# A change to a kernel

A Trainium2 kernel in raw Bass. Each change is traced through the code before it is run; then its result is given, and at the end why.

## The inputs

From the reference program:

~~~python
D_MODEL = 1024
BATCH = 1
SEQ = 128
DEPTH = 1
DEC_BATCH = 1
DEC_SEQ = 1024
PAST_LEN = 256
GRID_W = 64
D_MIX = D_MODEL
POOL_W = D_MIX // 2
POOL_WINDOWS = (2, 4, 8, 16)
N_POOL_GROUPS = 4
POOL_GROUP_DIM = POOL_W // N_POOL_GROUPS
MLSTM_W = D_MIX - POOL_W
MLSTM_HEADS = 4
MLSTM_HEAD_DIM = MLSTM_W // MLSTM_HEADS
QK_CONV_W = 3
CHUNK = 64
D_FF = 2816
N_GATE_COLS = 4 * MLSTM_HEADS
IN_COLS = POOL_W + 4 * MLSTM_W + N_GATE_COLS
ALPHA = (2.0 * DEPTH) ** 0.25
BETA = (8.0 * DEPTH) ** -0.25
LN_EPS = 1e-5
kernel_name = 'hybrid_pool_mlstm_diffusion_step'
_drawn_inputs = setup_inputs
def setup_inputs(seed: int = 0) -> dict:
    key = jax.random.key(seed)
    ks = jax.random.split(key, 26)
    f32 = jnp.float32
    def nrm(k, shape, s):
        return jax.random.normal(k, shape, f32) * s
    H, DH = MLSTM_HEADS, MLSTM_HEAD_DIM
    gate_base = jnp.array([0.0, 3.0, 0.0, 3.0], f32)[None, :, None]
    return {
        'x_prompt': nrm(ks[0], (BATCH, SEQ, D_MODEL), 1.0),
        'x_sample': nrm(ks[1], (DEC_BATCH, DEC_SEQ, D_MODEL), 1.0),
        'c': nrm(ks[2], (DEC_BATCH, D_MODEL), 1.0),
        'state_C': nrm(ks[3], (DEC_BATCH, DEPTH, 2, H, DH, DH), DH ** -0.5),
        'state_n': nrm(ks[4], (DEC_BATCH, DEPTH, 2, H, DH), 0.5),
        'state_m': nrm(ks[5], (DEC_BATCH, DEPTH, 2, H), 1.0),
        'c_ctx': nrm(ks[6], (D_MODEL,), 1.0),
        'w_ada': nrm(ks[7], (DEPTH, D_MODEL, 6 * D_MODEL), D_MODEL ** -0.5),
        'b_ada': nrm(ks[8], (DEPTH, 6 * D_MODEL), 0.02),
        'w_in': nrm(ks[9], (DEPTH, D_MODEL, IN_COLS), D_MODEL ** -0.5),
        'b_gates': (gate_base + nrm(ks[10], (DEPTH, 4, H), 0.5)).reshape(DEPTH, N_GATE_COLS),
        'w_qk_conv': nrm(ks[11], (DEPTH, QK_CONV_W, 2 * MLSTM_W), QK_CONV_W ** -0.5),
        'hn_g': 1.0 + nrm(ks[12], (DEPTH, MLSTM_W), 0.05),
        'w_pool': nrm(ks[13], (DEPTH, N_POOL_GROUPS, POOL_GROUP_DIM, POOL_GROUP_DIM), POOL_GROUP_DIM ** -0.5),
        'pool_scale': 1.0 + nrm(ks[14], (DEPTH, POOL_W), 0.05),
        'w_out': nrm(ks[15], (DEPTH, D_MIX, D_MODEL), BETA * D_MIX ** -0.5),
        'ln1_g': 1.0 + nrm(ks[16], (DEPTH, D_MODEL), 0.05),
        'ln1_b': nrm(ks[17], (DEPTH, D_MODEL), 0.02),
        'w_up': nrm(ks[18], (DEPTH, D_MODEL, 2 * D_FF), D_MODEL ** -0.5),
        'w_dw': nrm(ks[19], (DEPTH, 3, 3, D_FF), 1.0 / 3.0),
        'b_dw': nrm(ks[20], (DEPTH, D_FF), 0.02),
        'w_down': nrm(ks[21], (DEPTH, D_FF, D_MODEL), BETA * D_FF ** -0.5),
        'ln2_g': 1.0 + nrm(ks[22], (DEPTH, D_MODEL), 0.05),
        'ln2_b': nrm(ks[23], (DEPTH, D_MODEL), 0.02),
    }
def setup_inputs(seed=0):
    import zlib
    import numpy as np
    out = dict(_drawn_inputs(seed))
    spreads = {}
    factors = {'state_C': 8.0,
     'state_n': 8.0,
     'state_m': 8.0,
     'hn_g': 8.0,
     'pool_scale': 4.685,
     'ln1_b': 2.748,
     'b_dw': 8.0,
     'ln2_b': 2.913}
    for name, (base, spread) in spreads.items():
        noise = np.random.default_rng([zlib.crc32(name.encode()), seed]).standard_normal(out[name].shape)
        drawn = base * np.exp(spread * noise) if base else spread * noise
        out[name] = __import__('jax').numpy.asarray(drawn.astype(out[name].dtype))
    for name, factor in factors.items():
        out[name] = (out[name] * factor).astype(out[name].dtype)
    return out
~~~

## The kernel

This version passes the check below. Parts that the changes do not touch are left out, as marked.

~~~python
import concourse.bass as bass
from concourse import mybir
import numpy as np
from contextlib import ExitStack
F32 = mybir.dt.float32
F32R = mybir.dt.float32r
ALU = mybir.AluOpType
ACT = mybir.ActivationFunctionType
P = 128
DM = 1024
KT = DM // P
LAT, CTX = 1024, 128
T = LAT + CTX
NT = T // P
LT = NT - 1
GN = 384
NG = T // GN
GT = GN // P
H = 4
# ... lines 20 to 22 left out
FT = FF // P
NGATE = 16
ALPHA = 2.0 ** 0.25
EPS = 1e-5
QK_SCALE = float(P) ** -0.5
# ... lines 28 to 33 stand in the diff
U_UP = U_OUT + NG * KT * 2
U_DOWN = U_UP + FT * 4
U_END = U_DOWN + NG * FT * 2
V_C, V_CC, V_BADA, V_HN, V_PS, V_CONV, V_BDW, NV = 0, 8, 16, 64, 68, 72, 96, 118
A_SH1, A_SC1, A_G1, A_SH2, A_SC2, A_G2 = (KT * i for i in range(6))
AC = 256
N_ADA1 = 2 * DM // AC
N_ADA = 6 * DM // AC
# ... lines 42 to 55 left out
LATE_JOBS = (("pool", 3, 1), ("pool", 3, 2))
def layer(nc, x_prompt, x_sample, c, state_C, state_n, state_m, c_ctx, w_ada, b_ada, w_in, b_gates,
          w_qk_conv, hn_g, w_pool, pool_scale, w_out, ln1_g, ln1_b, w_up, w_dw, b_dw, w_down,
          ln2_g, ln2_b, inv_count, y_prompt, y_sample, new_C, new_n, new_m, scan_rows, gate_rows, pool_out, x1_rows):
    with ExitStack() as stack, nc.allow_non_contiguous_dma(reason="normaliser column of the state, stabiliser rows"):
# ... lines 61 to 70 left out
        whi = place("whi", [P, 2, UC], dt=F32R)
        wlo = place("wlo", [P, 2, UC], dt=F32R)
        ident = place("ident", [P, P])
        colv = place("colv", [P, NV])
# ... lines 75 to 92 left out
        qk = place("qk", [P, 2 * H, T], qk_at)
# ... lines 94 to 149 left out
        yt = place("yt", [P, 4, DM])
        tb = place("tb", [P, DM])
        lnrows = place("lnrows", [P, 2, DM])
        h2hi = place("h2hi", [P, KT, T], dt=F32R)
        h2lo = place("h2lo", [P, KT, T], dt=F32R)
        gs = place("gs", [P, T])
# ... lines 156 to 158 left out
        hm2 = place("hm2", [P, KT, P])
# ... lines 160 to 165 left out
        zt = place("zt", [P, 4, DM])
        zb = place("zb", [P, DM])
        grows2 = place("grows2", [P, 2, DM])
        lnrows2 = place("lnrows2", [P, 2, DM])
        assert top[0] <= hm2_at
        ps = stack.enter_context(nc.psum_tensor("ps", [P, 8, 512], F32))
        raw_in = [sem(f"raw_in{b}") for b in range(RAWN)]
        whi_ready, wlo_dve, wlo_pool, pe_unit = sem("whi_ready"), sem("wlo_dve"), sem("wlo_pool"), sem("pe_unit")
# ... lines 174 to 179 left out
        arow_ready, pe_adaT, graw_ready = sem("arow_ready"), sem("pe_adaT"), sem("graw_ready")
# ... lines 181 to 192 left out
        pool_y, pe_v, v_ready, pe_pool, po_ready = sem("pool_y"), sem("pe_v"), sem("v_ready"), sem("pe_pool"), sem("po_ready")
# ... lines 194 to 208 left out
        pe_out, out_used, t_added = sem("pe_out"), sem("out_used"), sem("t_added")
        g_mult = sem("g_mult")
        lvar, lrstd, lnorm, x1_ready = sem("lvar"), sem("lrstd"), sem("lnorm"), sem("x1_ready")
        y_out = [sem(f"y_out{b}") for b in range(4)]
        tb_ready, pe_yT, hm2_act, h2hi_ready, h2lo_ready = (sem("tb_ready"), sem("pe_yT"), sem("hm2_act"),
            sem("h2hi_ready"), sem("h2lo_ready"))
        g_out, conv_step, conv_ready, gelu_ready, u_ready = (sem("g_out"), sem("conv_step"), sem("conv_ready"),
            sem("gelu_ready"), sem("u_ready"))
        ushi_ready, uslo_ready = sem("ushi_ready"), sem("uslo_ready")
        ln2_in = sem("ln2_in")
        down_used, z_ready = sem("down_used"), sem("z_ready")
        def chain(engine, semaphore):
            count = [0]
            def link(ins):
                count[0] += 1
                ins.then_inc(semaphore, 1)
                engine.wait_ge(semaphore, count[0])
# ... lines 226 to 234 left out
        def grp(g):
            return slice(g * GN, (g + 1) * GN)
        def chunk(t):
            return slice(t * P, (t + 1) * P)
        def scan_chunks(s):
            return (s, LT - 1 - s) if s < LT else (LT, LT)
        def row0(d, ck):
            return DIR * d + ck
# ... lines 243 to 249 stand in the diff
            return (2 * GT * g + i + 6) % 8
        def lo_ready(n):
            pool_mix, pool_up, dve_down = U_OUT - U_LO, (U_OUT + U_UP) // 2 - U_LO, (U_UP - U_OUT) // 2 + U_LO
            if n < U_LO:
# ... lines 254 to 256 left out
            if n < U_UP:
                return (wlo_pool, pool_mix + (n - U_OUT) // 2 + 1) if n % 2 else (wlo_dve, U_LO + (n - U_OUT) // 2 + 1)
            if n < U_DOWN:
                return wlo_pool, pool_up + n - U_UP + 1
            return (wlo_pool, pool_up + U_DOWN - U_UP + (n - U_DOWN) // 2 + 1) if n % 2 else (
                wlo_dve, dve_down + (n - U_DOWN) // 2 + 1)
        def wait_lo(eng, n):
            eng.wait_ge(*lo_ready(n))
# ... lines 265 to 274 left out
        def _(sp):
            for src, r in ((c.rearrange("a (r f) -> (a r) f", f=P), V_C),
# ... lines 277 to 282 left out
                sp.dma_start(rowsv[r:r + src.shape[0], :], src).then_inc(rows_in, 16)
# ... lines 284 to 328 left out
            po_n = 0
            def spill_pool():
                nonlocal po_n
                g, r = po_n // 3, po_n % 3
                sp.wait_ge(pohi_ready, po_n + 1)
                sp.dma_start(pool_out[0, :, g, grp(r)], pohi[:, :].bitcast(F32)).then_inc(pohi_out, 16)
                sp.wait_ge(polo_ready, po_n + 1)
                sp.dma_start(pool_out[1, :, g, grp(r)], polo[:, :].bitcast(F32)).then_inc(polo_out, 16)
                po_n += 1
            for n in range(2 * NPROJ):
# ... lines 339 to 352 left out
                if n >= 23:
                    spill_pool()
            def scan_load(s):
# ... lines 356 to 359 left out
                                 ).then_inc(dm_in[s % 2][d], 16)
                if s < LT:
                    for d in both:
                        if s >= 1:
# ... lines 364 to 369 stand in the diff
            sp.wait_ge(pool_y, 4)
            scan_load(0)
            for d in both:
                sp.dma_start(Cs[:, d, :, 0:P], state_C[0, 0, d].rearrange("h k v -> k h v")).then_inc(cs_in, 16)
                sp.dma_start(Cs[:, d, :, P:P + 1],
                             state_n[0, 0, d].rearrange("h (k a) -> k h a", a=1)).then_inc(cs_in, 16)
            while po_n < 12:
                spill_pool()
            sp.wait_ge(growT_ready, 1)
            sp.dma_start(gate_rows.rearrange("g r f -> r g f"), growT[:, :, :]).then_inc(gate_out, 16)
            for s in range(NSTEP):
                if s + 1 < NSTEP:
                    scan_load(s + 1)
                if 2 * NPROJ + s + RAWN < U_OUT:
                    load_proj(2 * NPROJ + s + RAWN)
# ... lines 385 to 396 left out
            def load_x(t):
# ... lines 398 to 400 left out
                sp.dma_start(yt[:, t % 4, :], x_rows(x_sample, x_prompt, t)).then_inc(y_in[t % 4], 16)
            def store_x1(t):
                sp.wait_ge(x1_ready, t + 1)
                sp.dma_start(x1_rows[t], yt[:, t % 4, :]).then_inc(y_out[t % 4], 16)
# ... lines 405 to 408 left out
            for n in range(U_OUT + RAWN, U_UP):
                g, r = divmod(n - U_OUT, 2 * KT)
                if n in (U_OUT + 5, U_OUT + 6):
# ... lines 412 to 415 left out
                    sp.dma_start(lnrows[:, row, :], vector[0].partition_broadcast(P)).then_inc(ln_in, 16)
# ... lines 417 to 421 left out
                if n == U_OUT + 12:
                    sp.wait_ge(mixlo_ready, NG)
# ... lines 424 to 440 left out
            def load_up(i, col):
                for q in range(4):
                    if i is None:
                        wait_raw_free(sp, U_UP + q)
# ... lines 445 to 466 left out
            sp.wait_ge(pe_unit, U_DOWN)
            load_gate_rows(grows2, 1, grows_in)
            sp.dma_start(lnrows2[:, 0, :], ln2_g[0].partition_broadcast(P)).then_inc(ln2_in, 16)
            sp.dma_start(lnrows2[:, 1, :], ln2_b[0].partition_broadcast(P)).then_inc(ln2_in, 16)
            for b in range(4):
                sp.wait_ge(y_out[b], 16 * times(b))
            for t in range(GT):
                sp.dma_start(zt[:, t % 4, :], x1_rows[t]).then_inc(y_in[t % 4], 16)
# ... lines 475 to 500 left out
        def _(pe):
            mm = nc.tensor.matmul
# ... lines 503 to 518 left out
            def ada_transposes(j):
                pe.wait_ge(arow_ready, j + 1)
                for b in range(AC // P):
                    blk = j * AC // P + b
                    last = nc.tensor.transpose(ps[:, 6, 2 * blk:2 * blk + 2], arow[:, j % 2, b * P:(b + 1) * P],
                                               ident[0:2, 0:2])
                return last
# ... lines 526 to 541 left out
            ada_transposes(N_ADA1 - 1).then_inc(pe_adaT, 1)
# ... lines 543 to 564 left out
            def gate_transposes():
                pe.wait_ge(graw_ready, NG)
# ... lines 567 to 570 left out
            def proj_group(n, bank, g):
                for k in range(KT // 2):
                    kk = (n % 2) * KT // 2 + k
# ... lines 574 to 578 left out
            def misc_job(job):
                kind = job[0]
                if kind == "gT":
                    pe.wait_ge(gates_ready, 1)
                    nc.tensor.transpose(ps[:, 7, 0:P], gi[:, :], ident[:, :])
                    nc.tensor.transpose(ps[:, 7, P:2 * P], gf[:, :], ident[:, :]).then_inc(pe_gT, 1)
                elif kind == "grow":
                    pe.wait_ge(rows_ready, 1)
                    for j in range(2):
                        last = mm(ps[0:1, 7, j * P:(j + 1) * P], gcol[:, j:j + 1], ident[:, :], start=True, stop=True)
                    last.then_inc(pe_grow, 1)
                elif kind == "mcol":
                    pe.wait_ge(mrow_ready, 1)
                    mm(ps[:, 7, 0:1], mrow[0:1, :], one11[0:1, :], start=True, stop=True).then_inc(pe_mcol, 1)
                elif kind == "tok":
                    pe.wait_ge(exps_ready, 1)
                    for j, src in enumerate((Ac, Wr, enm)):
                        nc.tensor.transpose(ps[:, 7, j * P:(j + 1) * P], src[:, :], ident[:, :])
                    mm(ps[:, 7, 3 * P:4 * P], bc(gcol[:, 4:5], [P, P]), ident[:, :], start=True, stop=True).then_inc(pe_tok, 1)
                elif kind == "v":
                    _, h, part = job
                    pe.wait_ge(tok_ready, 1)
                    pe.wait_ge(tile_out, H + h + 1)
                    if jobs_done["v"]:
                        pe.wait_ge(v_ready, jobs_done["v"] + 1)
                    for ck in range(4 * part, min(4 * part + 4, NT)):
                        last = nc.tensor.transpose(ps[:, 7, (ck % 4) * P:(ck % 4 + 1) * P], qk[:, h, chunk(ck)], ident[:, :])
                    last.then_inc(pe_v, 1)
                    jobs_done["v"] += 1
                elif kind == "pool":
                    _, g, part = job
                    pe.wait_ge(v_ready, 13)
                    pe.wait_ge(wpl_in, 16)
                    pe.wait_ge(pool_y, g + 1)
                    if jobs_done["pool"]:
                        pe.wait_ge(po_ready, jobs_done["pool"])
                    mm(ps[:, 7, 0:GN], wpl[:, g, :], qk[:, H + g, grp(part)], start=True, stop=True).then_inc(pe_pool, 1)
                    jobs_done["pool"] += 1
            for n in range(2 * NPROJ):
# ... lines 618 to 633 left out
                last.then_inc(pe_unit, 1)
                if n and n % 2 == 0:
                    if n >= 4:
                        ada_transposes(N_ADA1 + n // 2 - 2)
# ... lines 638 to 640 left out
                if n in JOBS:
                    misc_job(JOBS[n])
            def o_unit(n, g):
                if g == 0:
                    wait_lo(pe, n)
                    if n % 2 == 0:
                        pe.wait_ge(tile_out, NPROJ - 1 if n == U_C else NPROJ + (n - U_C) // 2)
# ... lines 648 to 660 stand in the diff
                                           adaT[:, a:a + KT, :].rearrange("p k w -> p (k w)"), ident[:, :])
            last.then_inc(pe_grows, 1)
            o_unit(U_C, 2)
            def scores(s, d):
                ck = scan_chunks(s)[d]
                if s == 0:
                    pe.wait_ge(silu_done, 2 * H)
                    pe.wait_ge(tile_out, NPROJ)
                else:
                    pe.wait_ge(p_ready[d], s)
                for h in range(H):
                    last = mm(ps[:, 3 + d, h * P:(h + 1) * P], qk[:, H + h, chunk(ck)], qk[:, h, chunk(ck)],
# ... lines 673 to 754 left out
                    updates(s, 0)
                for ck in done[1:]:
                    h_transposes(ck)
            updates(LT, 1)
# ... lines 759 to 765 stand in the diff
                    last = nc.tensor.transpose(ps[:, bank + k // 4, (k % 4) * P:(k % 4 + 1) * P],
                                               tb[:, k * P:(k + 1) * P], ident[:, :])
                last.then_inc(pe_yT, 1)
            pe.wait_ge(tile_out, NPROJ + H)
# ... lines 770 to 773 left out
            for g in range(NG):
                for k in range(KT):
                    for half in range(2):
# ... lines 777 to 781 left out
                        for i in range(GT):
                            bank = out_bank(g, 2 * i + half)
                            if k == 0:
                                before = 2 * GT * g + 2 * i + half - 8
                                if before >= 0:
                                    pe.wait_ge(out_used, before + 1)
# ... lines 788 to 791 left out
                            for a, b in ((mixhi, whi), (mixhi, wlo), (mixlo, whi)):
                                last = mm(ps[:, bank, :], a[:, k, chunk(g * GT + i)], b[:, n % 2, :],
                                          start=(k == 0 and a is mixhi and b is whi), stop=(k == KT - 1 and a is mixlo))
                        last.then_inc(pe_unit, 1)
                    if g == 0 and k == 1:
# ... lines 797 to 825 stand in the diff
            def down_pair(g, pair, first=False, final_pair=False):
                for q in range(4):
                    ready, count = lo_ready(U_DOWN + g * 2 * FT + q)
                    pe.wait_ge(ready, 2 * pair + count)
                    if q % 2 == 0:
                        pe.wait_ge(uslo_ready, 2 * pair + (g * FT + q // 2 + 1))
                    for i in range(GT):
                        bank = down_bank(g, 2 * i + q % 2)
                        if first and q < 2:
# ... lines 835 to 838 left out
                            elif bank == 3:
                                pe.wait_ge(u_ready, FT)
                            elif bank == 0:
                                pe.wait_ge(g_out, FT)
# ... lines 843 to 846 left out
                    last.then_inc(pe_unit, 1)
# ... lines 848 to 853 left out
        def _(act):
            link = chain(act, act_chain)
            fn = nc.scalar.activation
            def hi(n):
                raw_wait(act, n)
                if n >= 2:
                    act.wait_ge(pe_unit, n - 1)
                fn(whi[:, n % 2, :], raw[:, n % RAWN, :], ACT.Copy).then_inc(whi_ready, 1)
            act.wait_ge(rows_in, 7 * 16)
            fn(rowsv[0:V_BADA, :], rowsv[0:V_BADA, :], ACT.Silu).then_inc(rows_silu, 1)
            act.wait_ge(pe_rows, 1)
            fn(colv[:, :], ps[:, 7, 0:NV], ACT.Copy).then_inc(cols_ready, 1)
            half = NTAP * FT // 2
            for i in range(N_ADA1):
                if i == 6:
                    act.wait_ge(pe_rows, 2)
                    fn(dwc[:, :].rearrange("p (j n) -> p j n", j=2),
                       ps[:, 7, P:3 * P].rearrange("p (j n) -> p j n", j=2)[:, :, 0:half], ACT.Copy).then_inc(cols_ready, 1)
                    act.wait_ge(wg_in, 16)
                    fn(wghi[:, :, :], wgr[:, :, :], ACT.Copy).then_inc(wghi_ready, 1)
                act.wait_ge(pe_ada, i + 1)
                fn(arow[:, i % 2, :], ps[0:2, 6, ADA_AT:ADA_AT + AC], ACT.Copy).then_inc(arow_ready, 1)
            act.wait_ge(ada_a, 1)
            for t in range(NT):
# ... lines 878 to 881 left out
                for k in range(KT // 2):
                    last = fn(hm[:, t % 2, k, :], ps[:, 2 * (t % 3), k * P:(k + 1) * P], ACT.Identity,
                              scale=ada1p[:, 0, k, w:w + 1], bias=adaT[:, A_SH1 + k, w:w + 1])
# ... lines 885 to 887 left out
                fn(h1hi[:, :, chunk(t)], hm[:, t % 2, :, :], ACT.Copy).then_inc(h1hi_ready, 1)
# ... lines 889 to 891 left out
            def po_evac(j):
                act.wait_ge(pe_pool, j + 1)
                if j >= 1:
                    act.wait_ge(polo_ready, j)
                    act.wait_ge(pohi_out, 16 * j)
                g = j // 3
                fn(po[:, :], ps[:, 7, 0:GN], ACT.Copy, scale=colv[:, V_PS + g:V_PS + g + 1]).then_inc(po_ready, 1)
                act.wait_ge(po_ready, j + 1)
                fn(pohi[:, :], po[:, :], ACT.Copy).then_inc(pohi_ready, 1)
            def silu(j):
                act.wait_ge(conv_done, j + 1)
                fn(qk[:, j, :], qk[:, j, :], ACT.Silu).then_inc(silu_done, 1)
            act.wait_ge(h1lo_ready, NT)
            for n in range(2 * NPROJ):
                job = JOBS.get(n - 1, ("",))
                if job[0] == "pool":
                    po_evac(3 * job[1] + job[2])
                hi(n + 2)
                if n % 2:
                    tile = n // 2
                    act.wait_ge(pe_unit, n + 1)
                    if tile < H:
                        dst = qk[:, H + tile, :]
                    elif tile < 2 * H:
                        dst = qk[:, tile - H, :]
                    else:
                        dst = work[:, tile % 2, :]
# ... lines 919 to 926 stand in the diff
                    link(fn(Wr[:, :], lf[:, :], ACT.Exp, scale=-1.0))
                    fn(Wr[:, :], Wr[:, :], ACT.Ln, bias=1.0).then_inc(ln_ready, 1)
                if n == 7:
                    act.wait_ge(exps_in, 1)
                    fn(ai[:, :], nM[:, :], ACT.Exp, bias=gcol[:, 2:3])
                    fn(enm[:, :], enm[:, :], ACT.Exp)
                    fn(gcol[:, 4:5], gcol[:, 4:5], ACT.Exp)
# ... lines 934 to 941 stand in the diff
                act.wait_ge(d_added[d], s + 1)
                D = Dm[:, s % 2, d, :, :]
                fn(D, D, ACT.Exp).then_inc(d_exp[d], 1)
            fin = [0]
            def h_evac():
                ck = final[fin[0]][1]
                act.wait_ge(pe_hT, fin[0] + 1)
                fn(qk[:, 0:H, chunk(ck)], ps[:, h_bank(ck), :].rearrange("p (h n) -> p h n", h=H), ACT.Copy
# ... lines 950 to 953 left out
            for s in range(NSTEP):
                n = U_C + s
                if n < U_OUT:
                    if s % 2:
                        act.wait_ge(pe_unit, n + 1)
                        fn(work[:, s // 2, :].rearrange("p (g n) -> p g n", g=NG), ps[:, 0:3, 0:GN], ACT.Copy).then_inc(tile_out, 1)
# ... lines 960 to 965 left out
            act.wait_ge(tile_out, NPROJ + H)
# ... lines 967 to 969 left out
            def mix_hi(g):
                act.wait_ge(ml_ready, g + 1)
                fn(mixhi[:, H:2 * H, grp(g)], qk[:, 0:H, grp(g)], ACT.Copy).then_inc(mixhi_ready, 1)
            def modulate2(t, bank):
                act.wait_ge(pe_yT, t + 1)
                if t >= 1:
                    act.wait_ge(h2lo_ready, t)
                w = who(t)
                for k in range(KT):
                    last = fn(hm2[:, k, :], ps[:, bank + k // 4, (k % 4) * P:(k % 4 + 1) * P], ACT.Identity,
                              scale=ada1p[:, 1, k, w:w + 1], bias=adaT[:, A_SH2 + k, w:w + 1])
                last.then_inc(hm2_act, 1)
                act.wait_ge(hm2_act, t + 1)
                fn(h2hi[:, :, chunk(t)], hm2[:, :, :], ACT.Copy).then_inc(h2hi_ready, 1)
# ... lines 984 to 998 left out
            for i in range(GT):
                modulate2((NG - 1) * GT + i, out_bank(NG - 1, 2 * GT))
            def up_tile(i, first=False, last_tile=False):
                for q in range(4):
                    m = q + 2
                    act.wait_ge(raw_in[m % 4], 16 * i + 16 * (U_UP // 4 + 1 + m // 4))
# ... lines 1005 to 1013 stand in the diff
                act.wait_ge(conv_ready, 1 * i + 1)
                fn(acc[:, :], acc[:, :], ACT.Gelu_apprx_tanh, bias=taps[:, NTAP:NTAP + 1]).then_inc(gelu_ready, 1)
            up_tile(0, first=True)
            with act.Fori(1, FT - 1) as i:
                up_tile(i)
            up_tile(FT - 1, last_tile=True)
            def down_pair(g, pair, last_pair=False):
                base = U_DOWN + g * 2 * FT
                for q in range(4):
                    if not (last_pair and g == NG - 1 and q >= 2):
                        m = q + 2
                        act.wait_ge(raw_in[m % 4], 16 * pair + 16 * (base // 4 + 1 + m // 4))
                        act.wait_ge(pe_unit, 4 * pair + (base + q + 1))
                        fn(whi[:, m % 2, :], raw[:, m % 4, :], ACT.Copy).then_inc(whi_ready, 1)
                    if q % 2 == 1:
                        if last_pair:
                            if g < NG - 1:
                                fn(ushi[:, q // 2, :], u[:, q // 2, grp(g + 1)], ACT.Copy).then_inc(ushi_ready, 1)
# ... lines 1032 to 1034 left out
            for b in range(2):
                fn(ushi[:, b, :], u[:, b, grp(0)], ACT.Copy).then_inc(ushi_ready, 1)
            gelu(FT - 1)
            act.wait_ge(u_ready, FT)
# ... lines 1039 to 1044 left out
        def _(pool):
# ... lines 1046 to 1050 left out
            def sub_hi(out, full, hi_part):
                return nc.gpsimd.tensor_tensor(out, full, hi_part.bitcast(F32), ALU.subtract)
            pool.wait_ge(consts_ready, 1)
            for t in range(NT):
                pool.wait_ge(var_ready, t + 1)
                nc.gpsimd.tensor_tensor(rstd[:, t % 4, :], mv[:, t % 4, 1:2], neghalf[:, 0, :], ALU.pow).then_inc(rstd_ready, 1)
                if t == 3:
                    pool.wait_ge(wghi_ready, 1)
                    sub_hi(wglo[:, :, :], wgr[:, :, :], wghi[:, :, :]).then_inc(wglo_ready, 1)
            for t in range(NT):
                pool.wait_ge(h1hi_ready, t + 1)
                sub_hi(h1lo[:, :, chunk(t)], hm[:, t % 2, :, :], h1hi[:, :, chunk(t)]).then_inc(h1lo_ready, 1)
# ... lines 1063 to 1108 left out
            def po_lo(j):
# ... lines 1110 to 1112 left out
                sub_hi(polo[:, :], po[:, :], pohi[:, :]).then_inc(polo_ready, 1)
            def lo(n):
                pool.wait_ge(whi_ready, n + 1)
                sub_hi(wlo[:, n % 2, :], raw[:, n % RAWN, :], whi[:, n % 2, :]).then_inc(wlo_pool, 1)
            def select(s, d):
# ... lines 1118 to 1122 left out
                if s < LT:
# ... lines 1124 to 1127 left out
                    tt(Qa[:, d, :, :], Qa[:, d, :, :], qk[:, 0:H, chunk(ck)], ALU.mult).then_inc(qa_ready[d], 1)
# ... lines 1129 to 1138 left out
            for s in range(NSTEP):
# ... lines 1140 to 1142 left out
                if s == LT - 1:
                    pool.wait_ge(pohi_out, 16 * 12)
                    pool.wait_ge(polo_out, 16 * 12)
                    pool.wait_ge(pe_unit, U_OUT)
# ... lines 1147 to 1157 left out
            tt(rsh[:, fin % 2, :, :], mvh[:, fin % 2, :, 1:2], neghalf[:, :, :], ALU.pow).then_inc(hrstd_ready, 1)
            def mix_lo(g):
                pool.wait_ge(mixhi_ready, g + 1)
                sub_hi(mixlo[:, H:2 * H, grp(g)], qk[:, 0:H, grp(g)], mixhi[:, H:2 * H, grp(g)]).then_inc(mixlo_ready, 1)
# ... lines 1162 to 1167 stand in the diff
            def gain_add(buf, t, rows, count, done):
                pool.wait_ge(g_mult, count)
                tt(buf[:, t % 4, :], buf[:, t % 4, :], rows[:, 1, :], ALU.add).then_inc(done, 1)
            for g in range(NG):
                if g == 1:
                    pool.wait_ge(ln_in, 32)
                j0, t0 = 2 * GT * (g - 1), GT * (g - 1)
                for r in range(2 * KT):
                    n = U_OUT + g * 2 * KT + r + 2
                    if n % 2 or n >= U_UP:
# ... lines 1178 to 1180 left out
                    if g >= 1:
                        if r in (3, 4, 5):
                            rstd_ln(j0 + r - 3)
                        if r in (10, 12, 13):
                            rstd_ln(j0 + GT + (10, 12, 13).index(r))
                        if r in (6, 8, 10):
                            t = t0 + (r - 6) // 2
                            gain_mult(yt, t, lnrows, t + 1)
# ... lines 1189 to 1202 stand in the diff
                    pool.wait_ge(whi_ready, 4 * i + (U_UP + m + 1))
                    sub_hi(wlo[:, m % 2, :], raw[:, m % 4, :], whi[:, m % 2, :]).then_inc(wlo_pool, 1)
            with pool.Fori(0, FT - 1) as i:
                up_tile(i)
# ... lines 1207 to 1209 left out
            def down_pair(g, pair, last_pair=False):
                base = U_DOWN + g * 2 * FT
                for q in (1, 3):
                    if not (last_pair and g == NG - 1 and q >= 2):
                        m = q + 2
                        pool.wait_ge(whi_ready, 4 * pair + (base + m + 1))
                        sub_hi(wlo[:, m % 2, :], raw[:, m % 4, :], whi[:, m % 2, :]).then_inc(wlo_pool, 1)
                    if not (last_pair and g == NG - 1):
                        pool.wait_ge(ushi_ready, 2 * pair + (g * FT + 2 + q // 2 + 1))
                        src = u[:, q // 2, grp(g + 1)] if last_pair else u[:, bass.ds(2 * pair + (2 + q // 2), 1), grp(g)]
                        sub_hi(uslo[:, q // 2, :], src, ushi[:, q // 2, :]).then_inc(uslo_ready, 1)
            for b in range(2):
                pool.wait_ge(ushi_ready, b + 1)
                sub_hi(uslo[:, b, :], u[:, b, grp(0)], ushi[:, b, :]).then_inc(uslo_ready, 1)
            for g in range(NG):
                down_pair(g, 0)
                down_pair(g, 1)
                if g >= 1:
                    for i in range(GT):
                        rstd_ln(2 * NT + (g - 1) * GT + i)
# ... lines 1230 to 1234 left out
                else:
                    for i in range(GT):
                        t = (g - 1) * GT + i
                        down_pair(g, 3 + 2 * i)
                        gain_mult(zt, t, lnrows2, NT + t + 1)
                        down_pair(g, 4 + 2 * i)
                        gain_add(zt, t, lnrows2, N_GM + t + 1, z_ready)
# ... lines 1242 to 1253 stand in the diff
            v = nc.vector
            tt, tsc, stt = v.tensor_tensor, v.tensor_scalar, v.scalar_tensor_tensor
            v.memset(one11[:, :], 1.0)
            v.memset(pick[:, :, :], 0.0).then_inc(ones_ready, 1)
# ... lines 1258 to 1261 left out
            def norm_stats(buf, slot, count, ready, load, load_count):
# ... lines 1263 to 1267 left out
                tsc(mv[:, slot, 1:2], mv[:, slot, 1:2], EPS, None, ALU.add).then_inc(ready, 1)
# ... lines 1269 to 1281 left out
            dve.wait_ge(pe_adaT, 1)
            dve.wait_ge(cols_ready, 2)
            ada_evac(0, A_G1)
            tsc(ada1p[:, 0, :, :], adaT[:, A_SC1:A_SC1 + KT, :], 1.0, None, ALU.add).then_inc(ada_a, 1)
# ... lines 1286 to 1292 left out
            def lo(n):
                dve.wait_ge(whi_ready, n + 1)
                tt(wlo[:, n % 2, :], raw[:, n % RAWN, :], whi[:, n % 2, :].bitcast(F32), ALU.subtract).then_inc(wlo_dve, 1)
            def graw_evac(g):
                dve.wait_ge(pe_gate, g + 1)
                v.tensor_copy(graw[:, grp(g)], ps[0:NGATE, 7, 0:GN]).then_inc(graw_ready, 1)
# ... lines 1299 to 1313 left out
            dve.wait_ge(pe_gate, NG + 1)
            gp = ps[:, 7, 0:NT * NGATE].rearrange("p (c g) -> p g c", g=NGATE)
            for typ in range(4):
                dst = (gi, gf)[typ % 2]
# ... lines 1318 to 1322 left out
            def gate_chain1():
# ... lines 1324 to 1326 left out
                stt(lf[:, :], fr[:, :], -1.0, fr[:, :], ALU.mult, ALU.max).then_inc(f_abs, 1)
# ... lines 1328 to 1341 left out
            def gate_chain3():
# ... lines 1343 to 1346 left out
                for d in both:
                    first = 0 if d == 0 else LT - 1
                    link(v.tensor_copy(mrow[:, rows_of(d, first)], m0row[:, d * H:(d + 1) * H]))
                for d in both:
                    for h in range(H):
                        r = row0(d, 0) + NT * h
                        if d == 0:
                            src, dst = slice(r, r + LT - 1), slice(r + 1, r + LT)
                        else:
                            src, dst = slice(r + LT - 1, r, -1), (slice(r + LT - 2, r - 1, -1) if r else slice(LT - 2, None, -1))
# ... lines 1357 to 1368 left out
            def gate_chain5():
                dve.wait_ge(pe_tok, 1)
                v.tensor_copy(tok[:, 0, :], ps[:, 7, 0:P])
                tsc(tok[:, 1, :], ps[:, 7, P:2 * P], QK_SCALE, None, ALU.mult)
# ... lines 1373 to 1376 left out
            def v_evac(h, part):
                j = 3 * h + part
                dve.wait_ge(pe_v, j + 1)
# ... lines 1380 to 1382 left out
            def conv(j):
                tile = 2 * H + j
                dve.wait_ge(tile_out, tile + 1)
                if j < H:
                    dve.wait_ge(pe_v, 3 * (j + 1))
                else:
# ... lines 1389 to 1395 stand in the diff
                        last = stt(dst[:, o], src[:, i_], w[a], dst[:, o], ALU.mult, ALU.add)
                    if a == 0:
                        link(last)
                last.then_inc(conv_done, 1)
# ... lines 1400 to 1402 left out
            def ada_half(n):
# ... lines 1404 to 1406 left out
                for k in range(KT // 2):
                    kk = (n % 2) * KT // 2 + k
                    for w, v0 in enumerate((V_C, V_CC)):
                        s_col = colv[:, v0 + kk:v0 + kk + 1]
                        if kk == 0:
                            last = tsc(aacc[:, w, :], adaw[:, n % 2, k, :], s_col, None, ALU.mult)
# ... lines 1413 to 1441 left out
            dve.wait_ge(pe_adaT, 2)
            ada_evac(A_G1, 6 * KT)
            tsc(ada1p[:, 1, :, :], adaT[:, A_SC2:A_SC2 + KT, :], 1.0, None, ALU.add).then_inc(ada_b, 1)
# ... lines 1445 to 1452 left out
            def p_make(s, d):
# ... lines 1454 to 1456 left out
                stt(D, ps[:, 3 + d, :], QK_SCALE, D, ALU.mult, ALU.mult).then_inc(p_ready[d], 1)
            def kw_make(s, d):
# ... lines 1459 to 1462 left out
                tt(kw[:, d, :, :], ps[:, 5, :].rearrange("p (h n) -> p h n", h=H),
                   head_cols(tok[:, 1, :], d, ck, [P, H, P]), ALU.mult).then_inc(kw_ready[d], 1)
# ... lines 1465 to 1512 left out
            def h_norm():
# ... lines 1514 to 1518 left out
                tt(hc, hc, bc(rsh[:, b, :, :], [P, H, P]), ALU.mult).then_inc(hn_ready, 1)
# ... lines 1520 to 1546 left out
            def ml(g):
                dve.wait_ge(sig_ready, 1)
                dve.wait_ge(hT_used, LT if g < NG - 1 else NT)
# ... lines 1550 to 1554 left out
            def residual(t, buf, tmp, rows, out_sem, out_count, used, before):
                g, i = t // GT, t % GT
                dve.wait_ge(y_in[t % 4], 16 * (t // 4 + 1 + before * times(t % 4)))
                for half in range(2):
                    dve.wait_ge(out_sem, out_count(g, i, half))
                    cols = slice(half * 512, (half + 1) * 512)
                    tt(tmp[:, cols], ps[:, (down_bank if before else out_bank)(g, 2 * i + half), :], rows[:, who(t), cols], ALU.mult).then_inc(used, 1)
                dve.wait_ge(used, 2 * (t + 1))
                link(stt(buf[:, t % 4, :], buf[:, t % 4, :], ALPHA, tmp[:, :], ALU.mult, ALU.add))
            def ln_stats(buf):
# ... lines 1565 to 1569 left out
                tsc(mv[:, slot, 1:2], mv[:, slot, 1:2], EPS, None, ALU.add).then_inc(lvar, 1)
# ... lines 1571 to 1578 left out
            def norm1(t):
                ln_norm(yt[:, t % 4, :], yt[:, t % 4, :], 2 * GT * (t // GT) + t % GT).then_inc(lnorm, 1)
            def stats2(t):
                dve.wait_ge(x1_ready, t + 1)
                ln_stats(yt[:, t % 4, :])
            def norm2(t):
                if t >= 1:
                    dve.wait_ge(pe_yT, t)
                ln_norm(tb[:, :], yt[:, t % 4, :], 2 * GT * (t // GT) + GT + t % GT).then_inc(tb_ready, 1)
            def h2_lo(t):
                dve.wait_ge(h2hi_ready, t + 1)
                tt(h2lo[:, :, chunk(t)], hm2[:, :, :], h2hi[:, :, chunk(t)].bitcast(F32), ALU.subtract).then_inc(h2lo_ready, 1)
            def gain_both(buf, t, rows, count, done):
                dve.wait_ge(lnorm, count)
                link(tt(buf[:, t % 4, :], buf[:, t % 4, :], rows[:, 0, :], ALU.mult))
                tt(buf[:, t % 4, :], buf[:, t % 4, :], rows[:, 1, :], ALU.add).then_inc(done, 1)
            for g in range(NG):
                if g == 1:
                    dve.wait_ge(grows_in, 32)
                a, b, c_ = (GT * (g - 1) + i for i in range(GT))
# ... lines 1599 to 1604 left out
                for r in range(2 * KT):
# ... lines 1606 to 1610 left out
                    if g >= 1:
                        if r == 1 and g >= 2:
                            h2_lo(a - 1)
# ... lines 1614 to 1616 left out
                        if r == 5:
                            norm1(a)
                            norm1(b)
                        if r == 6:
                            norm1(c_)
                        if r == 13:
                            stats2(c_)
# ... lines 1624 to 1650 stand in the diff
            def shifted(n, d):
                return slice(max(0, -d), n - max(0, d)), slice(max(0, d), n - max(0, -d))
            def up_tile(i, last_tile=False):
                def step(ins, m):
                    ins.then_inc(conv_step, 1)
                    dve.wait_ge(conv_step, n_conv * i + m)
                dve.wait_ge(g_out, i + 1)
                v.tensor_copy(taps[:, 0:NTAP], dwc[:, :].rearrange("p (t f) -> p t f", f=FT)[:, :, bass.ds(i, 1)])
                step(v.tensor_copy(taps[:, NTAP:NTAP + 1], colv[:, bass.ds(i + V_BDW, 1)]), 1)
                step(tsc(acc[:, :], gs[:, :], taps[:, 4:5], None, ALU.mult), 2)
                for m, (dy, dx) in enumerate(others):
                    tap = 3 * (dy + 1) + dx + 1
                    (ro, ri), (co, ci) = shifted(GRID_H, dy), shifted(GRID_W, dx)
                    step(stt(lat3[1][:, ro, co], lat3[0][:, ri, ci], taps[:, tap:tap + 1], lat3[1][:, ro, co],
                             ALU.mult, ALU.add), 3 + m)
# ... lines 1666 to 1676 left out
                dve.wait_ge(pe_unit, 4 * i + (U_UP + 4))
                tt(u[:, bass.ds(i, 1), :].rearrange("p a (g n) -> p (a g) n", g=NG),
                   acc[:, :].rearrange("p (g n) -> p g n", g=NG), ps[:, 3:6, 0:GN], ALU.mult).then_inc(u_ready, 1)
# ... lines 1680 to 1685 left out
            def res2(t):
                residual(t, zt, zb, grows2, pe_unit, lambda g, i, half: U_DOWN + (g + 1) * 2 * FT - 1 + half, down_used, 1)
            def norm3(t):
                ln_norm(zt[:, t % 4, :], zt[:, t % 4, :], 2 * NT + t).then_inc(lnorm, 1)
            def down_pair(g, pair, last_pair=False):
                base = U_DOWN + g * 2 * FT
                for m in (2, 4):
                    if not (last_pair and g == NG - 1 and m >= 4):
                        dve.wait_ge(whi_ready, 4 * pair + (base + m + 1))
                        tt(wlo[:, m % 2, :], raw[:, m % 4, :], whi[:, m % 2, :].bitcast(F32), ALU.subtract).then_inc(wlo_dve, 1)
            for g in range(NG):
# ... lines 1697 to 1704 left out
                if g >= 1:
                    res2(tiles[2])
                down_pair(g, 1)
                if g >= 1:
                    for t in tiles:
                        ln_stats(zt[:, t % 4, :])
# ... lines 1711 to 1716 left out
                down_pair(g, FT // 2 - 1, last_pair=True)
            a, b, c_ = range(NT - GT, NT)
            res2(a)
            ln_stats(zt[:, a % 4, :])
# ... lines 1721 to 1729 stand in the diff
            gain_both(zt, c_, lnrows2, NT + c_ + 1, z_ready)
_INS = ["x_prompt", "x_sample", "c", "state_C", "state_n", "state_m", "c_ctx", "w_ada", "b_ada", "w_in", "b_gates",
        "w_qk_conv", "hn_g", "w_pool", "pool_scale", "w_out", "ln1_g", "ln1_b", "w_up", "w_dw", "b_dw", "w_down",
        "ln2_g", "ln2_b"]
# ... lines 1734 to 1757 left out
~~~

## The check

Each version is built for the chip and then run in the instruction-level simulator with its race detector on. The run must end, and the outputs must be finite and agree with the reference within bounds. A version can fail by a data race, a semaphore race, a deadlock, NaN or inf, wrong values, a read of memory that it has not written, or a refusal by the build. The simulator fills memory that was never written with NaN and refuses most reads of bytes that still belong to an earlier tile. The race detector takes semaphore waits and drains, with what follows from them, as order. Queue order serves between TensorE's matmuls and transposes, except in the row-tile case below; on another engine it does not order a compute instruction's write after an earlier compute instruction's read, whatever the distance. It also counts as data races, when nothing orders them, two engines on one PSUM bank and 32-partition quadrant, reads included; two matmuls from different row tiles of one tiling mode into one bank and quadrant; and two Pool instructions in which different Q7 cores both read or both write the same 16 partitions, the cores being counted from each operand's start partition. A wait on an engine's compute instruction covers its earlier compute instructions. Most reads of SBUF or PSUM bytes last written under another tensor's name are refused, padding included.

## Change 1, to the kernel above

~~~diff
--- before.py
+++ after.py
@@ -28,6 +28,7 @@
 UC = 512
 RAWN = 4
 NPROJ = 16
+N_ACT_TAP = 6
 U_LO = 28
 U_C = 2 * NPROJ
 U_OUT = U_C + 2 * H
@@ -243,7 +244,7 @@
         def rows_of(d, ck):
             return slice(row0(d, ck), row0(d, ck) + NT * (H - 1) + 1, NT)
         NSTEP = NT
-        N_GM = NT - 2
+        N_GM = NT - 1
         def out_bank(g, i):
             return (2 * GT * g + i) % 8
         def down_bank(g, i):
@@ -364,6 +365,8 @@
                             sp.wait_ge(pe_num[d], 2 * s)
                         sp.dma_start(Qa[:, d, :, :], scan_rows[1, rows_of(d, scan_chunks(s)[d]), :].partition_broadcast(P)
                                      ).then_inc(qa_in[d], 16)
+            while po_n < 11:
+                spill_pool()
             sp.wait_ge(rows_out, 32)
             sp.wait_ge(pe_adaT, 2)
             sp.wait_ge(tok_ready, 1)
@@ -648,13 +651,13 @@
                 last = proj_group(n, g, g)
                 if g == NG - 1:
                     last.then_inc(pe_unit, 1)
+            misc_job(LATE_JOBS[0])
             ada_transposes(N_ADA - 2)
+            o_unit(U_C, 0)
             ada_rows(N_ADA - N_ADA1 - 1)
-            misc_job(LATE_JOBS[0])
-            o_unit(U_C, 0)
-            ada_transposes(N_ADA - 1).then_inc(pe_adaT, 1)
             misc_job(LATE_JOBS[1])
             o_unit(U_C, 1)
+            ada_transposes(N_ADA - 1).then_inc(pe_adaT, 1)
             pe.wait_ge(ada_b, 1)
             for j, a in enumerate((A_G1, A_G2)):
                 last = nc.tensor.transpose(ps[0:2 * KT, 6, j * P:(j + 1) * P],
@@ -759,7 +762,8 @@
             def y_transposes(t, g):
                 bank = out_bank(g, 2 * GT)
                 pe.wait_ge(tb_ready, t + 1)
-                pe.wait_ge(out_used, 2 * GT * (t // GT + 1))
+                if t < NT - GT:
+                    pe.wait_ge(out_used, 2 * GT * (t // GT + 1))
                 if t >= 1:
                     pe.wait_ge(hm2_act, t)
                 for k in range(KT):
@@ -797,29 +801,45 @@
                         h_transposes(LT)
                     if g >= 1 and k >= 5:
                         y_transposes((g - 1) * GT + k - 5, g)
+            def first_gate(q, g):
+                for k in range(KT // 2):
+                    kk = q * KT // 2 + k
+                    for a, b in ((whi, h2hi), (whi, h2lo), (wlo, h2hi)):
+                        last = mm(ps[:, 4 + g, 0:GN], a[:, q, k * P:(k + 1) * P], b[:, kk, grp(g)],
+                                  start=(kk == 0 and a is whi and b is h2hi), stop=(kk == KT - 1 and a is wlo))
+                return last
+            wait_lo(pe, U_UP)
+            wait_lo(pe, U_UP + 1)
+            for g in range(NG - 1):
+                pe.wait_ge(h2lo_ready, GT * (g + 1))
+                pe.wait_ge(out_used, 2 * (NT - GT) + g + 1)
+                for q in range(2):
+                    first_gate(q, g)
             for i in range(GT):
                 y_transposes((NG - 1) * GT + i, NG - 1)
+            pe.wait_ge(h2lo_ready, NT)
+            for q in range(2):
+                first_gate(q, NG - 1).then_inc(pe_unit, 1)
             def up_tile(i, first=False):
-                for q in range(4):
+                for q in range(2 if first else 0, 4):
                     ready, count = lo_ready(U_UP + q)
                     pe.wait_ge(ready, 4 * i + count)
                     if q == 0:
+                        pe.wait_ge(g_out, i)
+                    if q == 2:
                         if first:
-                            pe.wait_ge(out_used, 2 * NT)
+                            pe.wait_ge(g_out, 1)
                             pe.wait_ge(hm2_act, NT)
                         else:
-                            pe.wait_ge(g_out, i)
-                    if q == 2 and not first:
-                        pe.wait_ge(u_ready, i)
+                            pe.wait_ge(u_ready, i)
                     for g in range(NG):
-                        if first and q == 0:
-                            pe.wait_ge(h2lo_ready, GT * (g + 1))
                         for k in range(KT // 2):
                             kk = (q % 2) * KT // 2 + k
                             for a, b in ((whi, h2hi), (whi, h2lo), (wlo, h2hi)):
                                 last = mm(ps[:, 3 * (q // 2) + g, 0:GN], a[:, q % 2, k * P:(k + 1) * P], b[:, kk, grp(g)],
                                           start=(kk == 0 and a is whi and b is h2hi), stop=(kk == KT - 1 and a is wlo))
                     last.then_inc(pe_unit, 1)
+            pe.wait_ge(out_used, 2 * NT)
             up_tile(0, first=True)
             with pe.Fori(1, FT) as i:
                 up_tile(i)
@@ -919,8 +939,16 @@
                         if tile >= 2 * H + 2:
                             act.wait_ge(conv_done, tile - 2 * H - 1)
                     b0 = 3 * (tile % 2)
+                    j = tile - 2 * H
+                    if 0 <= j < N_ACT_TAP:
+                        if j < H:
+                            act.wait_ge(pe_v, 3 * (j + 1))
+                        else:
+                            act.wait_ge(pe_pool, 3 * (j - H + 1))
+                        fn(qk[:, j, :].rearrange("p (g n) -> p g n", g=NG), ps[:, b0:b0 + 3, 0:GN], ACT.Copy,
+                           scale=colv[:, V_CONV + KT + j:V_CONV + KT + j + 1])
                     fn(dst.rearrange("p (g n) -> p g n", g=NG), ps[:, b0:b0 + 3, 0:GN], ACT.Copy).then_inc(tile_out, 1)
-                    if 2 * H < tile:
+                    if 2 * H < tile < NPROJ - 1:
                         silu(tile - 2 * H - 1)
                 if n == 2:
                     act.wait_ge(f_abs, 1)
@@ -934,8 +962,9 @@
                     fn(Wr[:, :], Ac[:, :], ACT.Exp, bias=gcol[:, 5:6]).then_inc(exps_ready, 1)
             po_evac(9)
             po_evac(10)
+            silu(2 * H - 2)
+            po_evac(11)
             silu(2 * H - 1)
-            po_evac(11)
             act.wait_ge(pe_grows, 1)
             fn(growT[:, :, :], ps[0:2 * KT, 6, 0:2 * P].rearrange("p (g f) -> p g f", g=2), ACT.Copy).then_inc(growT_ready, 1)
             def d_exps(s, d):
@@ -1005,9 +1034,10 @@
                     act.wait_ge(pe_unit, 4 * i + (U_UP + q + 1))
                     fn(whi[:, m % 2, :], raw[:, m % 4, :], ACT.Copy).then_inc(whi_ready, 1)
                     if q == 1:
+                        g0 = 4 if first else 0
                         if not first:
                             act.wait_ge(conv_ready, i)
-                        fn(gs[:, :].rearrange("p (g n) -> p g n", g=NG), ps[:, 0:3, 0:GN], ACT.Copy).then_inc(g_out, 1)
+                        fn(gs[:, :].rearrange("p (g n) -> p g n", g=NG), ps[:, g0:g0 + 3, 0:GN], ACT.Copy).then_inc(g_out, 1)
                 if not last_tile:
                     gelu(i)
             def gelu(i):
@@ -1162,6 +1192,10 @@
             def rstd_ln(j):
                 pool.wait_ge(lvar, j + 1)
                 tt(rstd[:, j % 4, :], mv[:, j % 4, 1:2], neghalf[:, 0, :], ALU.pow).then_inc(lrstd, 1)
+            def h2_lo(t):
+                pool.wait_ge(h2hi_ready, t + 1)
+                pool.wait_ge(h2lo_ready, t)
+                sub_hi(h2lo[:, :, chunk(t)], hm2[:, :, :], h2hi[:, :, chunk(t)]).then_inc(h2lo_ready, 1)
             def gain_mult(buf, t, rows, count):
                 pool.wait_ge(lnorm, count)
                 tt(buf[:, t % 4, :], buf[:, t % 4, :], rows[:, 0, :], ALU.mult).then_inc(g_mult, 1)
@@ -1189,14 +1223,20 @@
                         if r in (7, 9, 11):
                             t = t0 + (r - 7) // 2
                             gain_add(yt, t, lnrows, t + 1, x1_ready)
-            j0, t0 = 2 * GT * (NG - 1), GT * (NG - 1)
-            for i in range(GT):
-                rstd_ln(j0 + i)
-            gain_mult(yt, t0 + 1, lnrows, t0 + 2)
-            pool.wait_ge(x1_ready, t0 + 1)
-            gain_add(yt, t0 + 1, lnrows, t0 + 1, x1_ready)
-            for i in range(GT):
-                rstd_ln(j0 + GT + i)
+            j0, a, b, c_ = 2 * GT * (NG - 1), NT - 3, NT - 2, NT - 1
+            rstd_ln(j0)
+            rstd_ln(j0 + 1)
+            gain_mult(yt, a, lnrows, a + 1)
+            rstd_ln(j0 + 2)
+            gain_add(yt, a, lnrows, a + 1, x1_ready)
+            rstd_ln(j0 + 3)
+            gain_mult(yt, b, lnrows, b + 1)
+            gain_add(yt, b, lnrows, b + 1, x1_ready)
+            h2_lo(a)
+            rstd_ln(j0 + 4)
+            rstd_ln(j0 + 5)
+            h2_lo(b)
+            h2_lo(c_)
             def up_tile(i):
                 for q in range(4):
                     m = q + 2
@@ -1242,12 +1282,14 @@
                 with pool.Fori(9, FT // 2 - 1) as pair:
                     down_pair(g, pair)
                 down_pair(g, FT // 2 - 1, last_pair=True)
-            t0 = (NG - 1) * GT
-            for i in range(GT):
-                rstd_ln(2 * NT + t0 + i)
-            gain_mult(zt, t0 + 1, lnrows2, NT + t0 + 2)
-            pool.wait_ge(z_ready, t0 + 1)
-            gain_add(zt, t0 + 1, lnrows2, N_GM + t0 + 1, z_ready)
+            j0, a, b = 2 * NT + (NG - 1) * GT, NT - 3, NT - 2
+            rstd_ln(j0)
+            rstd_ln(j0 + 1)
+            gain_mult(zt, a, lnrows2, NT + a + 1)
+            rstd_ln(j0 + 2)
+            gain_add(zt, a, lnrows2, N_GM + a + 1, z_ready)
+            gain_mult(zt, b, lnrows2, NT + b + 1)
+            gain_add(zt, b, lnrows2, N_GM + b + 1, z_ready)
         @block.vector
         def _(dve):
             link = chain(dve, dve_chain)
@@ -1389,7 +1431,8 @@
                     dve.wait_ge(pe_pool, 3 * (j - H + 1))
                 src, dst = work[:, tile % 2, :], qk[:, j, :]
                 w = [colv[:, V_CONV + KT * a + j:V_CONV + KT * a + j + 1] for a in range(3)]
-                link(tsc(dst, src, w[1], None, ALU.mult))
+                if j >= N_ACT_TAP:
+                    link(tsc(dst, src, w[1], None, ALU.mult))
                 for a in (0, 2):
                     for t0, t1 in ((0, LAT), (LAT, T)):
                         o, i_ = (slice(t0 + 1, t1), slice(t0, t1 - 1)) if a == 0 else (slice(t0, t1 - 1), slice(t0 + 1, t1))
@@ -1624,27 +1667,24 @@
                             h2_lo(a)
             a, b, c_ = range(NT - GT, NT)
             dve.wait_ge(ln_in, 32)
+            h2_lo(a - 1)
             res1(a)
-            h2_lo(a - 1)
             ln_stats(yt[:, a % 4, :])
             res1(b)
             norm1(a)
             ln_stats(yt[:, b % 4, :])
-            gain_both(yt, a, lnrows, a + 1, x1_ready)
             norm1(b)
             res1(c_)
             ln_stats(yt[:, c_ % 4, :])
+            norm1(c_)
             stats2(a)
-            norm1(c_)
             norm2(a)
+            dve.wait_ge(x1_ready, b + 1)
+            gain_both(yt, c_, lnrows, c_ + 1, x1_ready)
             stats2(b)
-            gain_both(yt, c_, lnrows, c_ + 1, x1_ready)
             norm2(b)
             stats2(c_)
-            h2_lo(a)
             norm2(c_)
-            h2_lo(b)
-            h2_lo(c_)
             lat3 = [x[:, 0:LAT].rearrange("p (r w) -> p r w", w=GRID_W) for x in (gs, acc)]
             others = [(dy, dx) for dx in (-1, 0, 1) for dy in (-1, 0, 1) if (dy, dx) != (0, 0)]
             n_conv = len(others) + 3
@@ -1721,9 +1761,8 @@
             res2(b)
             norm3(a)
             ln_stats(zt[:, b % 4, :])
-            gain_both(zt, a, lnrows2, NT + a + 1, z_ready)
+            res2(c_)
             norm3(b)
-            res2(c_)
             ln_stats(zt[:, c_ % 4, :])
             norm3(c_)
             dve.wait_ge(z_ready, b + 1)
~~~

### Trace

1. The diff, hunk by hunk.
- `N_ACT_TAP = 6`; `N_GM` goes from 7 to 8 (NT = 1152/128 = 9).
- SP spills pool output up to `po_n` 11 before its `rows_out` and `pe_adaT` waits.
- PE: `LATE_JOBS[0]` and `o_unit(U_C, 0)` move up; the last `ada_transposes` moves behind `LATE_JOBS[1]` and `o_unit(U_C, 1)`.
- PE: `y_transposes` drops `out_used` for t >= 6. New `first_gate` puts the first gate tile in banks 4..6; `up_tile(0)` starts at q = 2.
- ACT: centre tap of conv j < 6 goes straight into `qk[:, j]`; `silu(6)` and `silu(7)` move; the first `gs` copy reads banks 4:7.
- Pool: `h2_lo` for tiles 6..8, gains of tiles 6 and 7; the same gains in the `zt` tail.
- DVE: `conv` skips its tap for j < 6; both tails are reordered.

2. `N_GM`. Pool runs `gain_mult(yt)` for t = 0..5 in g = 1, 2, then for 6 and 7: 8 in total, the new constant. In the second norm `gain_add(zt, 6)` waits for 8+7 = 15, reached by the 15th `gain_mult`; tile 7 waits for 16. The counts agree.

3. Late projection order: can SP, PE and ACT form a ring? `LATE_JOBS[1]` waits `po_ready` 11, so for `po_evac(10)`, which waits `pohi_out` 160, ten spills. SP used to spill the tenth after `pe_adaT` 2, now behind `LATE_JOBS[1]`. The new `while po_n < 11` stands before that wait. Its eleventh spill needs `pohi_ready` 11 from `po_evac(10)`, fed by `LATE_JOBS[0]`, which needs only `po_ready` 10. `po_evac(11)` needs `pohi_out` 176, also covered. The twelfth spill comes after `pe_adaT` 2 as before. The ring is cut.

4. DVE in that region: `conv(7)` waits `pe_pool` 12. The last `ada_rows` still precedes `LATE_JOBS[1]`, and the last `ada_transposes`, with its `arow_ready` wait, is now later. Bank 6 keeps the order transposes(N_ADA-2), rows, transposes(last); late jobs use bank 7 and `o_unit` banks 0 and 1. `arow` evacuation lies in left-out lines.

5. ACT tap. For j = 0..3 it waits `pe_v` 3(j+1), for j = 4, 5 `pe_pool` 3 and 6: the waits `conv` had before writing `qk[:, j]`. The write precedes the `tile_out` copy; `conv` waits `tile_out` tile+1, which covers earlier ACT work. A pointer-scaled Copy from PSUM is already the form of `po_evac`, and the column V_CONV+KT+j equals `w[1]`. 3 x 384 = 1152 fills the row.

6. Can ACT starve PE here? At n = 17+2j ACT has already issued `hi(n+2)`, so `whi` does not hold PE up to unit n+2. JOBS is left out; however `po_evac(9)` after the loop and spills from n = 23 point to pool jobs at n = 22..31. Then `pe_pool` 6 comes after unit 27, exactly when ACT waits at n = 27; its `po_ready` 5 comes from `po_evac(4)` at the head of that trip. j = 6 would need job n = 30 at n = 29, which fits the limit of 6. For v, `pe_v` 12 must follow by n = 23, and pool jobs need `v_ready` 13 anyway. No printed line closes a cycle.

7. `silu`: the loop gives 0..5, then `silu(6)` and `silu(7)`, eight for `silu_done`. `silu(7)` follows `po_evac(11)`, and `conv(7)` needs only `pe_pool` 12. This is sound.

8. `first_gate` banks. `out_bank(2, ·)` is 4,5 (tile 6), 6,7 (tile 7), 0,1 (tile 8). Bank 4 waits `out_used` 13, bank 5 waits 14. Bank 6 needs 15: PE has passed `tb_ready` 9 through `y_transposes(8)`, and DVE issues `norm2(c_)` after `res1(c_)`. The Trainium skill makes two engines on one bank and quadrant a collision, so these matter; each is ordered.

9. `y_transposes` without `out_used` 18: tail banks are `out_bank(2, 6)` = 2 and 3. Their residual reader was tile 5, count 12; the previous ACT reader is covered by `hm2_act` t. `tb_ready` 7 comes after all of `res1`, too.

10. First up tile. `first_gate(q, 2)` increments `pe_unit` for q = 0 then 1, total two, after all groups; ACT overwrites `whi[0]` on U_UP+1 only then. U_UP = 40+48 = 88 is even, so slot q is right. The accumulation groups of banks 4, 5, 6 are separate, each starting at kk = 0. q = 2 writes banks 3..5: `g_out` 1 covers the ACT read of 4 and 5, `hm2_act` 9 covers bank 3. Tile 1 writes 0..2 after `out_used` 18 and `hm2_act` 9.

11. Does `wait_lo(pe, U_UP + 1)` come too early? Pool makes both in the g = 2 loop (r = 14, 15 give n = 88, 89, let through by `n >= U_UP`). ACT's `up_tile` begins at U_UP+2 and stands directly behind the tail `modulate2`, so both `hi` come before that.

12. Norm tail, run by hand. DVE: `h2_lo(5)`, which waits for `h2hi_ready` 6, with no need of `res1(6)`; `lvar` 13, 14; `norm1(6)` on `lrstd` 13; `norm1(7)`; `lvar` 15; `norm1(8)`. Pool: `rstd` 12, 13, mult 6 (`lnorm` 7), `rstd` 14, add 6 (`x1_ready` 7). DVE `stats2(6)` gives `lvar` 16; Pool `rstd` 15, mult and add 7 (`x1_ready` 8). DVE `norm2(6)`, then waits for 8 and adds 9. Pool `h2_lo(6)` needs `h2hi_ready` 7, from `norm2(6)`, already fed. `rstd` 16 and 17 follow `stats2(7)` and `stats2(8)`; the latter follows `norm2(7)`, which needs `pe_yT` 7. PE reaches that after groups 0 and 1, needing `h2lo_ready` 6. `modulate2(7)` needs 7, from Pool. All advance.

13. Two engines raise `h2lo_ready`: Pool waits `h2lo_ready` t first, so 7 follows DVE's 6. `x1_ready` and `z_ready` run 7, 8 (Pool, split by `g_mult` waits), 9 (DVE after waiting 8). `hm2` is rewritten only after `h2lo_ready` t. `mv` slot 0, rewritten for j = 16, follows `x1_ready` 8, which covers `norm1(6)`. `sub_hi` into `h2lo` has the `h1lo` form in SBUF.

14. `zt` tail: `rstd` 24, 25, mult 6, `rstd` 26 after `norm3(b)` and the stats of 8; adds then raise `z_ready` to 8, which DVE awaits. No cycle.

15. Weighed: the riskiest access is `first_gate` into banks still being drained by DVE, closed by `out_used` 2*(NT-GT)+g+1 and, for bank 6, `tb_ready` 9. The residual doubt is the left-out JOBS placement and `arow` lines. The forecast is a pass.

Verdict before the run: it passes the check (chance of passing: 83 in 100).

### Result

The version passed the check.

## Why change 1 passed

A near version deadlocked:

~~~text
DeadlockException: Deadlock detected!
simulate(): machine quiescent with 50 timeline(s) still parked — deadlock:
  core 0 I-2732: parked on SemWait { wait: SyncWait { sync_type: semaphore, id: 174, ant_name: Some("po_ready"), wait_mode: sem_ge_imm, wait_value: Some(11), wait_reg: None }, receive_overhead_ns: 29 }
  core 0 I-2750: parked on Devic
~~~

From that version to this one:

~~~diff
--- before.py
+++ after.py
@@ -366,4 +366,6 @@
                         sp.dma_start(Qa[:, d, :, :], scan_rows[1, rows_of(d, scan_chunks(s)[d]), :].partition_broadcast(P)
                                      ).then_inc(qa_in[d], 16)
+            while po_n < 11:
+                spill_pool()
             sp.wait_ge(rows_out, 32)
             sp.wait_ge(pe_adaT, 2)
~~~

The easiest place to break is the late pool work. Job `LATE_JOBS[1]` waits `po_ready` 11, which comes from `po_evac(10)`. That evacuation first waits `pohi_out` 16 * 10 = 160, so ten spills must have completed. The SP loop spills for n = 23 to 31, which is nine. The change also moves the last `ada_transposes`, which raises `pe_adaT` to 2, behind `LATE_JOBS[1]`.

Without `while po_n < 11:`, the tenth spill stands behind `sp.wait_ge(pe_adaT, 2)`. SP then waits for PE, PE for ACT, and ACT for SP. The near version stopped with a wait on `po_ready` for 11. The message names neither engine nor line, but that is likely PE's wait in `LATE_JOBS[1]`. The two inserted lines are the only difference, and they put the tenth spill ahead of the `pe_adaT` wait.

The eleventh spill adds no new ring: it needs `po_evac(10)` and its `polo` part, which `LATE_JOBS[0]` feeds, and that job needs only `po_ready` 10.

In the kernel before the change, `pe_adaT` 2 was raised before `LATE_JOBS[1]`, so the late spills could stay where they were. The rule comes from the code: its semaphore waits must form no cycle. The message bears it out.

On a chip. No chip run of this version is shown, and a pass in the simulator leaves that open.

The trace in hindsight. The forecast was right. Step 3 decided it: it named the ring through `LATE_JOBS[1]`, `po_evac(10)`, the tenth spill and `pe_adaT`, and closed it with `while po_n < 11`. One slip is in step 12: it lists `lvar` 14 before `norm1(6)`, but in the new code `norm1(a)` stands before `ln_stats` of tile 7; as `norm1(6)` needs only `lrstd` 13, which Pool makes from `lvar` 13, the conclusion stands. Recounted: nine spills in the loop, `pohi_out` 160 and 176, banks 4 to 7 then 0 and 1 for the last group, U_UP = 88, eight `gain_mult` per norm.

Step 6 inferred the place of the pool and v jobs in JOBS, which is left out, and step 4 left the `arow` evacuation open. The pass settles both for the simulator. The trace named no second fault.

To carry over. When a producer's increment is moved behind another job on its engine, follow that job's waits through every engine back to queues that wait for the moved increment, and count how many transfers are issued before that wait.
